# A change to a kernel

A Trainium2 kernel in Tile. Each change is traced through the code before it is run; then its result is given, and at the end why.

## The inputs

From the reference program:

~~~python
D_MODEL = 1024
BATCH = 1
SEQ = 1024
DEPTH = 1
DEC_BATCH = 8
DEC_SEQ = 1
PAST_LEN = 8192
PAGE_SIZE = 128
N_HEADS = 8
HEAD_DIM_K = 128
HEAD_DIM_V = 128
QK_DIM = N_HEADS * HEAD_DIM_K
V_DIM = N_HEADS * HEAD_DIM_V
QKV_DIM = 2 * QK_DIM + V_DIM
SHORT_CONV = 4
CHUNK = 64
CONF_DIM = D_MODEL // 2
CONF_CONV = 31
D_FF = 2816
FFN_CONV = 3
IN_COLS = QKV_DIM + V_DIM + 2 * N_HEADS + 2 * CONF_DIM + 2 * D_MODEL
NORM_EPS = 1e-6
kernel_name = "hybrid_gated_deltanet_conformer_convffn_step"
_first_inputs = setup_inputs
_narrow_inputs = setup_inputs
~~~

The reference program's inputs, by name, type and shape:

~~~text
x_prompt: float32 [1, 1024, 1024]
x_sample: float32 [8, 1, 1024]
state_delta: float32 [1, 8, 8, 128, 128]
state_qkv_conv: float32 [1, 8, 3, 3072]
state_conf_conv: float32 [1, 8, 30, 512]
state_ffn_conv: float32 [1, 8, 2, 5632]
norm_mix_w: float32 [1, 1024]
w_in: float32 [1, 1024, 7184]
conv_qkv_w: float32 [1, 4, 3072]
a_log: float32 [1, 8]
dt_bias: float32 [1, 8]
delta_norm_w: float32 [1, 128]
w_o_delta: float32 [1, 1024, 1024]
conf_conv_w: float32 [1, 31, 512]
conf_conv_b: float32 [1, 512]
conf_ln_w: float32 [1, 512]
conf_ln_b: float32 [1, 512]
w_o_conf: float32 [1, 512, 1024]
w_out: float32 [1, 1024, 1024]
norm_ffn_w: float32 [1, 1024]
w_up: float32 [1, 1024, 5632]
ffn_conv_w: float32 [1, 3, 5632]
ffn_conv_b: float32 [1, 5632]
w_down: float32 [1, 2816, 1024]
norm_final_w: float32 [1024]
~~~

## The kernel

This version passes the check below. Parts that the changes do not touch are left out, as marked.

~~~python
from contextlib import ExitStack
import numpy as np
import concourse.bass as bass
import concourse.tile as tile
from concourse import mybir
F32 = mybir.dt.float32
F32R = mybir.dt.float32r
I32 = mybir.dt.int32
AF = mybir.ActivationFunctionType
ALU = mybir.AluOpType
PSUM = bass.MemoryType.PSUM
DRAM = bass.MemoryType.DRAM
P = 128
D = 1024
KT = D // P
T = 1024
NB = 8
NT = T + NB
TH = 344
NTH = 3
NH = 8
NC = T // P
HB = 32
CONF = 512
CI = CONF // P
CW = 31
SC = 4
FF = 2816
NF = FF // P
FW = 3
EPS = 1e-6
MAGIC = 1597463007.0
# ... lines 33 to 37 left out
C_MEAN = C_X0 + 256
C_N = C_MEAN + 128
# ... lines 40 to 42 left out
C_ALL = C_SUF + 128
IN_SHAPES = dict(
# ... lines 45 to 47 left out
    const=(P, C_ALL), cqw=(P, NH, 3, SC), ccw=(P, CI, CW), ccv=(P, 3, CI), cfw=(P, 2 * NF, FW), cfb=(P, 2 * NF),
    nrm=(P, 3, KT), dnw=(P, 1), bab=(16, 1), alog=(1, NH),
# ... lines 50 to 55 left out
def body(tc, I, O):
    nc = tc.nc
    top = ExitStack()
    R = dict(reuse_waits="tile")
    def mul(out, a, b):
        nc.vector.tensor_tensor(out=out, in0=a, in1=b, op=ALU.mult)
    def add(out, a, b):
        nc.vector.tensor_tensor(out=out, in0=a, in1=b, op=ALU.add)
    def sub(out, a, b):
        nc.vector.tensor_tensor(out=out, in0=a, in1=b, op=ALU.subtract)
    def stt(out, a, s, b, op0, op1):
        nc.vector.scalar_tensor_tensor(out=out, in0=a, scalar=s, in1=b, op0=op0, op1=op1)
    def split(hi, lo, x):
        nc.scalar.copy(hi, x)
        sub(lo, x, hi.bitcast(F32))
    with top:
        top.enter_context(tc.manual_schedule(engines={mybir.EngineType.PE}))
        dram = top.enter_context(tc.tile_pool(name="dram", bufs=1, space=DRAM))
        cp = top.enter_context(tc.tile_pool(name="const", bufs=1, side="left", **R))
        wp = top.enter_context(tc.tile_pool(name="wp", bufs=2, side="left", **R))
        ap = top.enter_context(tc.tile_pool(name="act", bufs=1, side="left", **R))
        mmp = top.enter_context(tc.tile_pool(name="mmp", bufs=2, space=PSUM, **R))
        const = cp.tile([P, C_N], F32, name="const")
        ident = const[:, C_ID:C_ID + P]
        ones = cp.tile([P, P], F32, name="ones")
        nc.vector.memset(ones, 1.0)
        M1 = const[:, C_M1:C_M1 + P]
        M2 = const[:, C_M2:C_M2 + P]
        X0c = const[:, C_X0:C_X0 + 256]
        meanm = const[:, C_MEAN:C_MEAN + P]
        nrm = cp.tile([P, 3, KT], F32, name="nrm")
        th = [(t * TH, TH, TH if t < 2 else T - 2 * TH) for t in range(NTH)]
        def rsqrt(out, x, pool, shape, iters=3):
            t = pool.tile(shape, F32, tag="rs_t", name="rs_t")
            nc.vector.tensor_scalar(out=out.bitcast(I32), in0=x.bitcast(I32), scalar1=-0.5, scalar2=MAGIC,
                                    op0=ALU.mult, op1=ALU.add)
            for _ in range(iters):
# ... lines 93 to 113 stand in the diff
                wlist += [I["wga"][h - 1], I["wga"][h]]
            else:
                wlist += [I["wb"][h // 2], I["wa"][h // 2]]
            if h > 0:
                wlist.append(I["wz"][h - 1])
            wlist += [I["wk"][h], I["wq"][h], I["wv"][h]]
        wlist.append(I["wz"][NH - 1])
# ... lines 121 to 126 stand in the diff
            lo = pool.tile([P, kt, P], F32R, tag=ltag, name="wlo", bufs=bufs)
# ... lines 128 to 138 stand in the diff
                wstate["ready"].append(load_w(wlist[wstate["i"]], wp))
                wstate["i"] += 1
            return wstate["ready"].pop(0)
        bg = []
        def tick():
            for job in list(bg):
                if job["wait"] > 1:
                    job["wait"] -= 1
                    continue
                try:
                    job["wait"] = int(2 * (next(job["gen"]) or 1))
# ... lines 150 to 157 stand in the diff
            while not job["done"]:
                tick()
        def gemm(ps, w, rhs, kt, sel=None):
            wh, wl = w
            rh, rl = rhs
            parts = ((wh, rh), (wl, rh), (wh, rl))
# ... lines 164 to 170 stand in the diff
                                 stop=k == kt - 1 and i == 2)
                if n % 4 == 3:
                    tick()
        def mmtile():
            return mmp.tile([P, TH], F32, tag="mm", name="mm")
        cst = ExitStack()
        cf = cst.enter_context(tc.tile_pool(name="conf", bufs=1, side="left", **R))
        hhi = [ap.tile([P, KT, TH], F32R, tag=f"ahi{t}", name=f"hhi{t}") for t in range(NTH)]
# ... lines 179 to 197 stand in the diff
                nc.tensor.matmul(rb[:, o:o + n], r[0:n, j:j + 1].to_broadcast([n, P]), ident[0:n, 0:n],
                                 start=True, stop=True)
            return rb[:, 0:w]
        cqw = cp.tile([P, NH, 3, SC], F32, name="cqw")
        ccw = cp.tile([P, CI, CW], F32, name="ccw")
        ccv = cp.tile([P, 3, CI], F32, name="ccv")
        dnw = cp.tile([P, 1], F32, name="dnw")
        bab = cp.tile([16, 1], F32, name="bab")
        alog = cp.tile([P, NH], F32, name="alog")
        d_gc = dram.tile([2, NH * NC, P], F32, name="d_gc")
        d_dec = dram.tile([2, NB, NH], F32, name="d_dec")
        d_og = dram.tile([2, NH, P, T], F32, name="d_og")
        d_c = dram.tile([CI, P, T], F32, name="d_c")
        d_ga = dram.tile([KT, P, NT], F32, name="d_ga")
        d_gb = dram.tile([KT, P, NT], F32, name="d_gb")
        d_ch = dram.tile([2, CI, P, NT], F32, name="d_ch")
# ... lines 214 to 222 left out
        sgp = hs.enter_context(tc.tile_pool(name="sgp", bufs=4, side="right", **R))
        hstk = ExitStack()
        flags = dict()
        Xs = []
        hp = hstk.enter_context(tc.tile_pool(name="hp", bufs=1, side="right", **R))
        pst = hs.enter_context(tc.tile_pool(name="pst", bufs=3, space=PSUM, **R))
        psc = hs.enter_context(tc.tile_pool(name="psc", bufs=1, space=PSUM, **R))
        qpo = hp.tile([P, 24, SC - 1], F32, name="qpo")
        cpo = cf.tile([P, CI, CW - 1], F32, name="cpo")
        tt = hp.tile([P, NC, P], F32, name="tt")
# ... lines 233 to 239 stand in the diff
                ((hp, "zT", 2), (hp, "zT", 2), (hp, "pt", 2), (hp, "kt", 1))
# ... lines 241 to 329 stand in the diff
            cum = hp.tile([P, 3, P], F32, tag="kt", name="cum")
            nc.sync.dma_start(cum.rearrange("p a b -> p (a b)"), I["const"][:, C_TRI:C_ALL])
            tri, mid, suf = cum[:, 0], cum[:, 1], cum[:, 2]
            def carve(*sh):
                n = int(np.prod(sh))
# ... lines 335 to 337 left out
            btp = trp()
            btv = btp[:, 0:144].rearrange("p (c e) -> p c e", e=16)
            for c in range(NC):
                nc.tensor.transpose(btv[:, c, :], bas[:, c * P:(c + 1) * P], ident[0:16, 0:16])
            nc.tensor.transpose(btv[0:NB, NC, :], bas[:, T:NT], ident[0:16, 0:16])
            yield 2
            bt = carve(NC + 1, 16)
            nc.vector.memset(bt[:, NC, :], 0.0)
            nc.vector.tensor_copy(bt[:, 0:NC, :], btv[:, 0:NC, :])
            nc.vector.tensor_copy(bt[0:NB, NC, :], btv[0:NB, NC, :])
# ... lines 348 to 354 stand in the diff
            nc.scalar.activation(e, ab, AF.Exp, scale=-1.0)
            nc.vector.tensor_scalar(out=s, in0=e, scalar1=2.0, scalar2=None, op0=ALU.add)
            nc.vector.reciprocal(out=s2, in_=s)
            mul(s, e, s2)
            mul(s2, s, s)
            nc.vector.tensor_scalar(out=pl, in0=s2, scalar1=1.0 / 17, scalar2=None, op0=ALU.mult)
            for d in (15, 13, 11, 9, 7, 5, 3):
                stt(pl, pl, 1.0 / d, s2, ALU.add, ALU.mult)
            stt(pl, pl, 1.0, s, ALU.add, ALU.mult)
            nc.vector.tensor_scalar(out=e, in0=al, scalar1=0.0, scalar2=None, op0=ALU.max)
            stt(pl, pl, 2.0, e, ALU.mult, ALU.add)
            stt(g, pl, -1.0, ng.unsqueeze(1).to_broadcast(sh), ALU.mult, ALU.mult)
# ... lines 367 to 378 left out
            for i, src in enumerate((gcc, gam)):
                rp = trp()
                nc.tensor.transpose(rp[0:NG, 0:P], src.rearrange("p h c -> p (h c)"), ident)
                gr = carve(P)[0:NG]
# ... lines 383 to 392 left out
        def qkv_tile(h, j, dst, sq):
            w = cqw[:, h, j, :]
            raws = []
            def ev(t, ps, t0, n, npr):
                raw = hp.tile([P, SC - 1 + TH], F32, tag="raw", name="raw", bufs=2)
# ... lines 398 to 408 left out
                for i in (2, 1, 0):
                    stt(d, raw[:, i:i + npr], w[:, i:i + 1], d, ALU.mult, ALU.add)
                nc.scalar.activation(d, d, AF.Silu)
            tiles3([(next_w(), ev)])
        def z_tile(h, dst):
            def ev(t, ps, t0, n, npr):
                nc.scalar.activation(dst[:, t0:t0 + npr], ps[:, 0:npr], AF.Silu)
                if t == 2:
                    nc.scalar.activation(zdec[:, h, :], ps[:, npr:n], AF.Silu)
            tiles3([(next_w(), ev)])
        def glu_tiles(i):
            u = cf.tile([P, CW - 1 + T], F32, tag="u", name="u")
            stc = cf.tile([P, NB, CW], F32, tag="stc", name="stc")
# ... lines 422 to 438 stand in the diff
            nc.sync.dma_start(O["cs"][i], stc)
            acc = cf.tile([P, T], F32, tag="cacc", name="cacc")
            nc.scalar.activation(acc, u[:, CW - 1:CW - 1 + T], AF.Identity, bias=ccv[:, 0, i:i + 1],
                                 scale=ccw[:, i, CW - 1:CW])
            for j in range(CW - 1):
                for o in (0, 512):
                    stt(acc[:, o:o + 512], u[:, j + o:j + o + 512], ccw[:, i, j:j + 1], acc[:, o:o + 512], ALU.mult, ALU.add)
                    yield 1 + (j % 3 == 0)
            nc.sync.dma_start(d_c[i], acc)
            mul(stc, stc, ccw[:, i, :].unsqueeze(1).to_broadcast([P, NB, CW]))
            nc.vector.tensor_reduce(out=cdec[:, i, :], in_=stc, op=ALU.add, axis=mybir.AxisListType.X)
            nc.vector.tensor_scalar(out=cdec[:, i, :], in0=cdec[:, i, :], scalar1=ccv[:, 0, i:i + 1], scalar2=None,
                                    op0=ALU.add)
        CP = NT // 4
        def conf_norm():
            for q in range(4):
                t0 = q * CP
                c = cf.tile([P, CI, CP], F32, tag="u", name="c")
                scr = cf.tile([P, 3, CP], F32, tag="cacc", name="cscr")
                s, acc, sq = scr[:, 0], scr[:, 1], scr[:, 2]
                npr = min(CP, T - t0)
# ... lines 460 to 468 left out
                for i in range(CI):
                    sub(c[:, i, :], c[:, i, :], mp[:, 0:CP])
                    nc.scalar.activation(acc if i == 0 else sq, c[:, i, :], AF.Square)
                    if i:
                        add(acc, acc, sq)
                yield 9
                rb = yield from col_rsqrt_g(cf, trp, trp, acc, CP, 1.0 / CONF)
                for i in range(CI):
                    stt(c[:, i, :], c[:, i, :], ccv[:, 1, i:i + 1], rb, ALU.mult, ALU.mult)
                    nc.scalar.activation(c[:, i, :], c[:, i, :], AF.Silu, bias=ccv[:, 2, i:i + 1])
                    oh = cf.tile([P, CP], F32R, tag="stc" if i % 2 else "coh", name="chh")
                    ol = cf.tile([P, CP], F32R, tag="sb" if i % 2 else "col", name="cll")
                    split(oh, ol, c[:, i, :])
                    for x, v in enumerate((oh, ol)):
                        nc.sync.dma_start(d_ch[x, i, :, t0:t0 + CP], v.bitcast(F32))
                    yield
# ... lines 485 to 491 stand in the diff
            tiles3([(next_w(), gate_ev(dst))])
        cs = [slice(c * P, (c + 1) * P) for c in range(NC)]
        def sumsq(src, ss):
            for half in range(2):
                g = trp()
                gv = g.rearrange("p (c i) -> p c i", i=P)
                for i in range(4):
                    nc.tensor.transpose(gv[:, i, :], src[:, cs[half * 4 + i]], ident)
                for i in range(4):
                    c = half * 4 + i
                    jk = hp.tile([P, P], F32, tag="jk", name="jk")
                    nc.scalar.activation(jk, gv[:, i, :], AF.Square, accum_out=ss[:, c:c + 1])
                yield 2
        def delta_a(X):
            h, kT = X["h"], X["kT"]
# ... lines 507 to 512 left out
            sc = hp.tile([P, 4, NC], F32, tag="sc", name="sc", bufs=2)
            brk, c1, nc1g, rqs = [sc[:, i, :] for i in range(4)]
# ... lines 515 to 518 left out
            stt(nc1g, c1, -1.0, gam[:, h, :], ALU.mult, ALU.mult)
            while h > 0 and "qdone" not in Xs[h - 1]:
# ... lines 521 to 523 left out
            gr = hp.tile([P, NC, P], F32, tag="gr", name="gr")
            nc.sync.dma_start(gr.rearrange("p c i -> p (c i)"),
                              d_gc[0, h * NC:(h + 1) * NC].rearrange("c i -> (c i)").unsqueeze(0).broadcast_to([P, T]))
            yield 2
            while h > 0 and "dt" not in Xs[h - 1]:
                yield
            am = hp.tile([P, NC, P], F32, tag="am", name="am")
# ... lines 531 to 540 stand in the diff
                gv = g.rearrange("p (c i) -> p c i", i=P)
                for i in range(4):
                    c = half * 4 + i
                    nc.tensor.matmul(gv[:, i, :], kT[:, cs[c]], kT[:, cs[c]], start=True, stop=True)
                for i in range(4):
                    c = half * 4 + i
                    stt(am[:, c, :], gv[:, i, :], c1[:, c:c + 1], am[:, c, :], ALU.mult, ALU.mult)
                yield
            for b in range(4):
                nc.sync.dma_start(d_a[b].rearrange("c i j -> i c j"),
                                  am[HB * b:HB * (b + 1), :, HB * b:HB * (b + 1)])
# ... lines 552 to 572 left out
                nc.sync.dma_start(dt[HB * b:HB * (b + 1)].rearrange("p c r -> p (c r)"),
                                  d_x[:, b].rearrange("i c r -> i (c r)"))
            yield 14 if h == NH - 1 else 22 if h == 0 else 18
            X.update(dt=dt, d_x=d_x)
        def delta_q(X):
# ... lines 578 to 592 stand in the diff
            yield 3
            for half in range(2):
                g = trp()
                gv = g.rearrange("p (c i) -> p c i", i=P)
                for i in range(4):
                    c = half * 4 + i
                    nc.tensor.matmul(gv[:, i, :], kT[:, cs[c]], qT[:, cs[c]], start=True, stop=True)
                mul(pt[:, 4 * half:4 * half + 4, :], gv, pt[:, 4 * half:4 * half + 4, :])
                yield
            ss = hp.tile([P, NC], F32, tag="ss", name="ss")
            yield from sumsq(qT, ss)
            nc.vector.tensor_scalar(out=ss, in0=ss, scalar1=EPS, scalar2=None, op0=ALU.add)
# ... lines 605 to 611 stand in the diff
                yield
            am, pt = X["am"], X["pt"]
            brk, c1, nc1g, rqs = X["sc"]
            kt = hp.tile([P, NC, P], F32, tag="kt", name="kt")
            vs = hp.tile([P, NC, P], F32, tag="vs", name="vs")
            for src, dst, scl in ((vT, vs, brk), (kT, kt, eg[:, h, :])):
                for half in range(2):
                    g = trp()
                    gv = g.rearrange("p (c i) -> p c i", i=P)
                    for i in range(4):
                        nc.tensor.transpose(gv[:, i, :], src[:, cs[half * 4 + i]], ident)
# ... lines 623 to 635 left out
            zs = hp.tile([P, NC, HB], F32, tag="zs", name="zs")
            xs = hp.tile([P, NC, HB], F32, tag="xs", name="xs")
            ev, odd = (slice(0, 32), slice(64, 96)), (slice(32, 64), slice(96, 128))
# ... lines 639 to 663 left out
            t1 = hp.tile([64, NC, 64], F32, tag="zs", name="t1")
            z2 = hp.tile([64, NC, 64], F32, tag="xs", name="z2")
# ... lines 666 to 682 left out
            for c in range(NC):
                if c > 0:
                    pk = psc.tile([P, P], F32, tag="ch", name="pk")
# ... lines 686 to 714 left out
        def delta_c(X):
            h, oo, ms, rqs = X["h"], X["oo"], X["ms"], X["sc"][3]
# ... lines 717 to 719 left out
            x = hp.tile([P, NC], F32, tag="fx", name="fx")
# ... lines 721 to 733 left out
            for qr in range(4):
# ... lines 735 to 739 left out
                og = oo[:, 2 * qr:2 * qr + 2, :].rearrange("p c i -> p (c i)")
# ... lines 741 to 807 left out
        def decode_end():
            X = Xs[NH - 1]
# ... lines 810 to 814 left out
            ps3 = trp()
# ... lines 816 to 824 left out
        def og_load():
            slots = (("Sb", "vb"), ("zT", "kT"), ("qT", "pt"), ("gr", "ab"), ("am", "vT"), ("kt", "vs"), ("tt", "kT"),
                     ("qT", "pt"))
            X, W = Xs[NH - 1], Xs[NH - 2]
            ready = (lambda: "dec" in X, lambda: "done" in W and "zT" in X, lambda: "chained" in W,
                     lambda: "qdone" in X and "dt" in X, lambda: "merged" in X) + (lambda: "chained" in X,) * 3
            for h in range(NH):
                while not ready[h]():
                    yield
                for i, og in enumerate((oghi, oglo)):
# ... lines 835 to 841 stand in the diff
                split(oghi[h][:, T:NT], oglo[h][:, T:NT], ogd[:, h, :])
            flags["og"] = True
        jb = []
        def chain_b():
            for h in range(NH):
                while len(Xs) <= h:
                    yield
                yield from delta_b(Xs[h])
# ... lines 850 to 862 stand in the diff
            if h % 2:
                gate(d_ga[h - 1])
                gate(d_ga[h])
            else:
                if conv:
                    finish(conv)
                u, stc = glu_tiles(h // 2)
                conv = spawn(conf_conv(h // 2, u, stc))
            if h == 0:
                spawn(chain_b())
            if h > 0:
                wait_x(h - 3, "done")
# ... lines 875 to 880 left out
            kT = hp.tile([P, T], F32, tag="kT", name="kT", bufs=2)
            qkv_tile(h, 1, kT, sq_)
            X = dict(h=h, kT=kT)
            ja = spawn(delta_a(X))
            qT = hp.tile([P, T], F32, tag="qT", name="qT", bufs=2)
# ... lines 886 to 896 left out
        wait_x(NH - 3, "done")
# ... lines 898 to 902 left out
        def conf_tail():
            while not conv["done"]:
                yield
            yield from conf_norm()
        cj = spawn(conf_tail())
        for m in range(KT):
            gate(d_gb[m])
        while not ("og" in flags and "done" in Xs[NH - 1]):
            tick()
        mhi = [ap.tile([P, KT, TH], F32R, tag=f"ahi{t}", name=f"mhi{t}") for t in range(NTH)]
        mlo = [ap.tile([P, KT, TH], F32R, tag=f"alo{t}", name=f"mlo{t}") for t in range(NTH)]
        c0st = ExitStack()
        chi, clo = [None] * NTH, [None] * NTH
        def load_c0():
# ... lines 917 to 923 stand in the diff
                v[t] = [og[k][:, 0:TH] for k in range(CI * (t - 1), CI * t)]
                for k in range(CI):
                    (nc.sync if t == 1 else nc.sync).dma_start(v[t][k].bitcast(F32), d_ch[i, k, :, t * TH:(t + 1) * TH])
        for m in range(KT):
            w = next_w()
            for t, (t0, n, npr) in enumerate(th):
                sa = sgp.tile([P, TH], F32, tag="sg", name="sga")
# ... lines 931 to 938 stand in the diff
            if m == KT - 2:
                finish(cj)
                cst.close()
                load_c0()
        sas = (("raw", 2), ("zs", 1), ("raw", 2), ("xs", 1))
        for m in range(KT):
            w = next_w()
            for t, (t0, n, npr) in enumerate(th):
                sg = sgp.tile([P, TH], F32, tag="sg", name="sgb")
                nc.sync.dma_start(sg, d_gb[m, :, t0:t0 + TH])
                g, bufs = sas[(NTH * m + t) % 4]
                sa = hp.tile([P, TH], F32, tag=g, name="sa", bufs=bufs)
# ... lines 951 to 959 stand in the diff
        fst = ExitStack()
        rp_ = fst.enter_context(tc.tile_pool(name="res", bufs=1, side="right", **R))
        x1 = [rp_.tile([P, KT, TH], F32, name=f"x1_{t}") for t in range(NTH)]
        nsp = fst.enter_context(tc.tile_pool(name="nsp", bufs=1, side="right", **R))
        mm2 = fst.enter_context(tc.tile_pool(name="mm2", bufs=4, space=PSUM, **R))
        psn2 = fst.enter_context(tc.tile_pool(name="psn2", bufs=1, space=PSUM, **R))
        alt = dict(i=0)
# ... lines 967 to 974 left out
        def sq_acc(t, src, m, key):
# ... lines 976 to 978 left out
            else:
                sq = nsp.tile([P, TH], F32, tag="nsq", name="nsq", bufs=2)
# ... lines 981 to 983 left out
        op_ = ost.enter_context(tc.tile_pool(name="op", bufs=2, side="right", **R))
        wo = [None] * KT
        h2hi, h2lo = [None] * NTH, [None] * NTH
        def norm2(t):
            yield 3
            rb = yield from col_rsqrt_g(nsp, psc_, psb_, nacc[t], TH, 1.0 / D)
# ... lines 990 to 999 left out
        for t, (t0, n, npr) in enumerate(th):
            for m in range(KT):
                if t == 0 and m + 1 < KT:
                    load_wo(m + 1)
                xs = op_.tile([P, TH], F32, tag="xs", name="xs")
# ... lines 1005 to 1028 left out
        def up_mm(i, raw, acc):
            nc.gpsimd.memset(raw[:, 0:FW - 1], 0.0)
            def ev(t, ps, t0, n, npr):
                nc.scalar.copy(raw[:, FW - 1 + t0:FW - 1 + t0 + npr], ps[:, 0:npr])
                nc.scalar.activation(acc[:, t0:t0 + npr], ps[:, 0:npr], AF.Identity, bias=cfb[:, i:i + 1],
                                     scale=cfw[:, i, 2:3])
# ... lines 1035 to 1037 left out
        def up_taps(i, raw, acc, lo=0, hi=T):
# ... lines 1039 to 1082 left out
        def up_last(f):
# ... lines 1084 to 1086 left out
            def act(t):
                lo, hi, end = t * TH, min((t + 1) * TH, T), (t + 1) * TH
# ... lines 1089 to 1093 left out
            for t in range(NTH):
# ... lines 1095 to 1098 left out
                if t == 0:
                    wh = ap.tile([P, 2, KT, P], F32R, tag="ahi0", name="wdh")
                    wl = ap.tile([P, 2, KT, P], F32R, tag="alo0", name="wdl")
                    for i in range(2):
                        wd[f - 1 + i] = split_w(I["wdn"][f - 1 + i], wh[:, i], wl[:, i])
                elif t == 1:
                    yh[f] = ap.tile([P, NT], F32R, tag="ahi1", name="yh")
                    yl[f] = ap.tile([P, NT], F32R, tag="alo1", name="yl")
                    act(0)
                    act(1)
                else:
                    act(2)
        def get_wd(g):
            for f in range(G * g, G * g + G):
                wd[f] = load_w(I["wdn"][f], fp_, "wdh", "wdl", 2)
        def down_mt(fs, m, t):
            t0 = t * TH
            ps = mmtile2()
            n, last = 0, 3 * len(fs) - 1
            for f in fs:
                whm, wlm = wd[f][0][:, m, :], wd[f][1][:, m, :]
                for w, y in ((whm, yh), (whm, yl), (wlm, yh)):
                    nc.tensor.matmul(ps, w, y[f][:, t0:t0 + TH], start=n == 0, stop=n == last)
                    n += 1
            add(x1[t][:, m, :], x1[t][:, m, :], ps)
        NGR = NF // G
        for g in range(NGR - 1):
            up_pair(G * g)
            up_pair(G * g + 1)
            if g > 0:
                for m in range(KT):
                    for t in range(NTH):
                        down_mt((G * g - 2, G * g - 1), m, t)
            get_wd(g)
        up_pair(NF - 2)
        up_last(NF - 1)
        nc.sync.dma_start(O["fp"], fpo)
        nc.sync.dma_start(O["fs"], stf)
        def final(t):
            t0, n, _ = th[t]
            yield 1
            rb = yield from col_rsqrt_g(nsp, psc_, psb_, nacc[t], TH, 1.0 / D, 2)
# ... lines 1141 to 1146 stand in the diff
                down_mt(range(NF - 4, NF), m, t)
                sq_acc(t, x1[t][:, m, :], m, "nf")
            fj = spawn(final(t))
        finish(fj)
        fst.close()
def _const():
    c = np.zeros((P, C_ALL), np.float32)
    i = np.arange(P)
    c[:, C_ID:C_ID + P] = np.eye(P)
# ... lines 1156 to 1158 left out
    x0 = np.zeros((P, HB, 8), np.float32)
    for p in range(P):
        for s in range(8):
            x0[p, 4 * s + p // HB, s] = 1.0
    c[:, C_X0:C_X0 + 256] = x0.reshape(P, 256)
# ... lines 1164 to 1168 left out
def _layout(a):
# ... lines 1170 to 1183 left out
    d = dict(
# ... lines 1185 to 1189 left out
        const=_const(),
# ... lines 1191 to 1193 left out
        nrm=np.stack([chan(a["norm_mix_w"][0]), chan(a["norm_ffn_w"][0]), chan(a["norm_final_w"])], 1),
        dnw=a["delta_norm_w"][0][:, None],
        bab=np.concatenate([np.zeros(8, np.float32), a["dt_bias"][0]])[:, None], alog=a["a_log"],
# ... lines 1197 to 1205 left out
def _unlayout(r):
# ... lines 1207 to 1216 left out
    qs = r["qs"].transpose(1, 2, 0, 3, 4).reshape(P, 24, NB, SC)
# ... lines 1218 to 1227 left out
def kernel(**inputs):
# ... lines 1229 to 1232 left out
    ins = {k: nc.dram_tensor("in_" + k, a.shape, F32, kind="ExternalInput").ap() for k, a in arrays.items()}
# ... lines 1234 to 1238 left out
~~~

## The check

Each version is built for the chip and then run in the instruction-level simulator with its race detector on. The run must end, and the outputs must be finite and agree with the reference within bounds. A version can fail by a data race, a semaphore race, a deadlock, NaN or inf, wrong values, a read of memory that it has not written, or a refusal by the build. The simulator fills memory that was never written with NaN and refuses most reads of bytes that still belong to an earlier tile. Tile gives a tile its slot at its first write; tiles of one tag take their slots in the order in which the code first writes them, while other ready work may be reordered; a deadlock over slots is found when the kernel is built. The race detector takes semaphore waits and drains, with what follows from them, as order. Queue order serves between TensorE's matmuls and transposes, except in the row-tile case below; on another engine it does not order a compute instruction's write after an earlier compute instruction's read, whatever the distance. It also counts as data races, when nothing orders them, two engines on one PSUM bank and 32-partition quadrant, reads included; two matmuls from different row tiles of one tiling mode into one bank and quadrant; and two Pool instructions in which different Q7 cores both read or both write the same 16 partitions, the cores being counted from each operand's start partition. A wait on an engine's compute instruction covers its earlier compute instructions. Most reads of SBUF or PSUM bytes last written under another tensor's name are refused, padding included.

## Change 1, to the kernel above

~~~diff
--- before.py
+++ after.py
@@ -93,21 +93,6 @@
                 mul(t, out, out)
                 stt(t, t, -0.5, x, ALU.mult, ALU.mult)
                 stt(out, t, 1.5, out, ALU.add, ALU.mult)
-        def wide_rsqrt(ps, scale, r, x, t):
-            halves = (slice(0, TH // 2), slice(TH // 2, TH))
-            for v in halves:
-                nc.vector.tensor_scalar(out=x[:, v], in0=ps[:, v], scalar1=scale, scalar2=EPS, op0=ALU.mult,
-                                        op1=ALU.add)
-            for v in halves:
-                nc.vector.tensor_scalar(out=r[:, v].bitcast(I32), in0=x[:, v].bitcast(I32), scalar1=-0.5,
-                                        scalar2=MAGIC, op0=ALU.mult, op1=ALU.add)
-            for _ in range(3):
-                for v in halves:
-                    mul(t[:, v], r[:, v], r[:, v])
-                for v in halves:
-                    stt(t[:, v], t[:, v], -0.5, x[:, v], ALU.mult, ALU.mult)
-                for v in halves:
-                    stt(r[:, v], t[:, v], 1.5, r[:, v], ALU.add, ALU.mult)
         wlist = [I["wba"]]
         for h in range(NH):
             if h % 2:
@@ -121,6 +106,7 @@
         for src in ("wgb", "wod", "woc"):
             wlist += [I[src][m] for m in range(KT)]
         wstate = dict(i=0, ready=[], n=len(wlist))
+        weng = dict(e=nc.gpsimd)
         def load_w(src, pool, htag="whi", ltag="wlo", bufs=3):
             kt = src.shape[1]
             hi = pool.tile([P, kt, P], F32R, tag=htag, name="whi", bufs=bufs)
@@ -128,11 +114,11 @@
             return split_w(src, hi, lo)
         def split_w(src, hi, lo):
             kt = src.shape[1]
-            with ExitStack():
-                for k in range(0, kt, 4):
-                    raw = wp.tile([P, 4, P], F32, tag="wraw", name="wraw")
-                    nc.sync.dma_start(raw, src[:, k:k + 4, :])
-                    split(hi[:, k:k + 4], lo[:, k:k + 4], raw)
+            for k in range(0, kt, 4):
+                raw = wp.tile([P, 4, P], F32, tag="wraw", name="wraw")
+                nc.sync.dma_start(raw, src[:, k:k + 4, :])
+                nc.scalar.copy(hi[:, k:k + 4], raw)
+                weng["e"].tensor_tensor(out=lo[:, k:k + 4], in0=raw, in1=hi[:, k:k + 4].bitcast(F32), op=ALU.subtract)
             return hi, lo
         def next_w():
             while wstate["i"] < wstate["n"] and len(wstate["ready"]) < 3:
@@ -150,8 +136,8 @@
                 except StopIteration:
                     job["done"] = True
                     bg.remove(job)
-        def spawn(gen):
-            job = dict(gen=gen, wait=1, done=False)
+        def spawn(gen, wait=1):
+            job = dict(gen=gen, wait=wait, done=False)
             bg.append(job)
             return job
         def finish(job):
@@ -164,7 +150,7 @@
             if sel is None:
                 seq = [(k, i) for k in range(kt) for i in range(3)]
             else:
-                seq = [(k, i) for i in sel for k in range(kt)]
+                seq = [(k, i) for k in range(kt) for i in sel]
             for n, (k, i) in enumerate(seq):
                 lhs, r = parts[i]
                 nc.tensor.matmul(ps, lhs[:, k, :], r(k), start=k == 0 and i == 0,
@@ -179,19 +165,23 @@
         hlo = [ap.tile([P, KT, TH], F32R, tag=f"alo{t}", name=f"hlo{t}") for t in range(NTH)]
         def hrhs(t):
             return (lambda k: hhi[t][:, k, :]), (lambda k: hlo[t][:, k, :])
-        def col_rsqrt_g(pool, ps1, ps2, acc, w, scale, wait=4):
+        def col_rsqrt_g(pool, ps1, ps2, acc, w, scale, wait=4, urgent=False):
             nj = -(-w // P)
             cols = [(j, j * P, min(P, w - j * P)) for j in range(nj)]
             ps = ps1()
-            r = pool.tile([P, nj], F32, tag="nrm_r", name="nrm_r")
-            x = pool.tile([P, nj], F32, tag="nrm_x", name="nrm_x")
+            r = pool.tile([P, nj], F32, tag="nrm_r", name="nrm_r", bufs=2)
+            x = pool.tile([P, nj], F32, tag="nrm_x", name="nrm_x", bufs=2)
             nc.vector.memset(x, 1.0)
+            parts = acc if isinstance(acc, list) else [acc]
             for j, o, n in cols:
-                nc.tensor.matmul(ps[0:n, j:j + 1], acc[:, o:o + n], ones[:, 0:1], start=True, stop=True)
-            for j, o, n in cols:
-                nc.vector.tensor_scalar(out=x[0:n, j:j + 1], in0=ps[0:n, j:j + 1], scalar1=scale, scalar2=EPS,
-                                        op0=ALU.mult, op1=ALU.add)
-            rsqrt(r, x, pool, [P, nj])
+                for i, a in enumerate(parts):
+                    nc.tensor.matmul(ps[0:n, j:j + 1], a[:, o:o + n], ones[:, 0:1], start=i == 0,
+                                     stop=i == len(parts) - 1)
+            with tc.high_priority() if urgent else ExitStack():
+                for j, o, n in cols:
+                    nc.vector.tensor_scalar(out=x[0:n, j:j + 1], in0=ps[0:n, j:j + 1], scalar1=scale, scalar2=EPS,
+                                            op0=ALU.mult, op1=ALU.add)
+                rsqrt(r, x, pool, [P, nj])
             yield wait
             rb = ps2()
             for j, o, n in cols:
@@ -233,7 +223,7 @@
         nc.gpsimd.memset(tt, 0.0)
         def trp():
             return pst.tile([P, 512], F32, tag="tr", name="tr")
-        def load_x(t):
+        def load_x(t, between={}):
             t0 = t * TH
             slots = ((hp, "vs", 1), (hp, "am", 1), (hp, "vb", 1), (hp, "oo", 1)), \
                 ((hp, "vT", 1), (hp, "ab", 1), (hp, "gr", 1), (hp, "Sb", 1)), \
@@ -241,89 +231,140 @@
             xs_ = [p.tile([P, 2, TH], F32, tag=g, name="xt", bufs=b) for p, g, b in slots[t]]
             for k in range(0, KT, 2):
                 nc.sync.dma_start(xs_[k // 2], I["xT"][k:k + 2, :, t0:t0 + TH].rearrange("k p t -> p k t"))
+                if k in between:
+                    between[k]()
             return [xs_[k // 2][:, k % 2, :] for k in range(KT)]
-        def apply1(t, xk, rb):
+        def apply1(t, xk, rb, pk=()):
             for k in range(KT):
                 stt(xk[k], xk[k], nrm[:, 0, k:k + 1], rb, ALU.mult, ALU.mult)
                 nc.scalar.copy(hhi[t][:, k, :], xk[k])
             for k in range(KT):
-                sub(hlo[t][:, k, :], xk[k], hhi[t][:, k, :].bitcast(F32))
-        def sq_sum(xk):
-            acc = hp.tile([P, TH], F32, tag="kT", name="acc", bufs=2)
+                ins = (nc.gpsimd if k in pk else nc.vector).tensor_tensor(
+                    out=hlo[t][:, k, :], in0=xk[k], in1=hhi[t][:, k, :].bitcast(F32), op=ALU.subtract)
+            return ins
+        last = {}
+        def norm1(t, xk, acc, wait):
+            if wait:
+                yield wait
+            rb = yield from col_rsqrt_g(hp, trp, trp, acc, TH, 1.0 / D, 4, True)
+            last[t] = apply1(t, xk, rb, () if t == 1 else (2, 4, 6))
+        w0, w1, w2 = [[wp.tile([P, KT, P], F32R, tag=g, name=g, bufs=3) for g in ("whi", "wlo")] for _ in range(3)]
+        raw0 = [wp.tile([P, 4, P], F32, tag="wraw", name="wraw") for _ in range(2)]
+        raw1 = cf.tile([P, KT, P], F32, tag="cacc", name="raw1")
+        raw2 = hp.tile([P, KT, P], F32, tag="kT", name="raw2", bufs=2)
+        acc1, acc2 = [hp.tile([P, 2, TH], F32, tag="kT", name="accs", bufs=2)[:, i, :] for i in range(2)]
+        acc0 = hp.tile([P, TH], F32, tag="xs", name="acc0")
+        sqt = [hp.tile([P, TH], F32, tag="raw", name="sq", bufs=2) for _ in range(2)]
+        qs = [hp.tile([P, 2, TH], F32, tag="qT", name="sq", bufs=2) for _ in range(2)]
+        sqt += [qs[0][:, 0, :], qs[0][:, 1, :], qs[1][:, 0, :]]
+        acc1b = qs[1][:, 1, :]
+        def raw_load(i):
+            return lambda: nc.sync.dma_start(raw0[i], wlist[0][:, 4 * i:4 * i + 4, :])
+        def sq_add(acc, x, first, eng=nc.gpsimd):
+            if first:
+                nc.scalar.activation(acc, x, AF.Square)
+                return
+            sq = sqt.pop(0)
+            sqt.append(sq)
+            nc.scalar.activation(sq, x, AF.Square)
+            eng.tensor_tensor(out=acc, in0=acc, in1=sq, op=ALU.add)
+        def split_h(w, raw, i):
+            split(w[0][:, 4 * i:4 * i + 4], w[1][:, 4 * i:4 * i + 4], raw)
+        with tc.manual_schedule(engines={mybir.EngineType.DVE, mybir.EngineType.Activation}):
+            dmy = hp.tile([P, 1], F32, tag="fx", name="dmy")
+            nc.scalar.activation(dmy, ones[:, 0:1], AF.Silu)
+            nc.scalar.dma_start(nrm, I["nrm"])
+            x0 = load_x(0, {0: raw_load(0), 4: raw_load(1)})
+            nc.sync.dma_start(raw1, wlist[1])
+            x1_ = load_x(1)
+            nc.sync.dma_start(raw2, wlist[2])
+            nc.sync.dma_start(const, I["const"][:, 0:C_N])
+            x2_ = load_x(2)
             for k in range(KT):
-                if k == 0:
-                    nc.scalar.activation(acc, xk[k], AF.Square)
-                else:
-                    sq = hp.tile([P, TH], F32, tag="qT", name="sq", bufs=2)
-                    nc.scalar.activation(sq, xk[k], AF.Square)
-                    nc.gpsimd.tensor_tensor(out=acc, in0=acc, in1=sq, op=ALU.add)
-            return acc
-        def norm1(t, xk, acc, wait):
-            yield wait
-            rb = yield from col_rsqrt_g(hp, trp, trp, acc, TH, 1.0 / D)
-            apply1(t, xk, rb)
-        with tc.manual_schedule(engines={mybir.EngineType.DVE, mybir.EngineType.Activation}):
-            x0 = load_x(0)
-            raw0 = [wp.tile([P, 4, P], F32, tag="wraw", name="wraw") for _ in range(2)]
+                nc.scalar.activation(hhi[0][:, k, :], x0[k], AF.Copy, scale=nrm[:, 0, k:k + 1])
+                stt(hlo[0][:, k, :], x0[k], nrm[:, 0, k:k + 1], hhi[0][:, k, :].bitcast(F32), ALU.mult, ALU.subtract)
+                if k in (1, 5):
+                    split_h(w0, raw0[k // 4], k // 4)
+                if k % 2:
+                    sq_add(acc0, x0[k - 1], k == 1)
+                    sq_add(acc0, x0[k], False)
             for i in range(2):
-                nc.sync.dma_start(raw0[i], wlist[0][:, 4 * i:4 * i + 4, :])
-            nc.sync.dma_start(nrm, I["nrm"])
-            nc.sync.dma_start(const, I["const"][:, 0:C_N])
-            x1_, x2_ = load_x(1), load_x(2)
-            sp0 = trp()[:, 0:TH]
-            for k in range(0, KT, 2):
-                s0 = hp.tile([P, TH], F32, tag="qT", name="s0", bufs=2)
-                s1 = hp.tile([P, TH], F32, tag="raw", name="s1", bufs=2)
-                nc.scalar.activation(s0, x0[k], AF.Square)
-                mul(s1, x0[k + 1], x0[k + 1])
-                add(s0, s0, s1)
-                nc.tensor.matmul(sp0, ones, s0, start=k == 0, stop=k == KT - 2)
-            w0 = [wp.tile([P, KT, P], F32R, tag=g, name=g, bufs=3) for g in ("whi", "wlo")]
+                split_h(w1, raw1[:, 4 * i:4 * i + 4], i)
+            for k in range(4):
+                sq_add(acc1, x1_[k], k == 0)
+                sq_add(acc1b, x1_[4 + k], k == 0, nc.vector)
             for i in range(2):
-                split(w0[0][:, 4 * i:4 * i + 4], w0[1][:, 4 * i:4 * i + 4], raw0[i])
-            wstate["ready"].append(w0)
-            wstate["i"] = 1
-            acc1 = sq_sum(x1_)
-            rb0 = hp.tile([P, TH], F32, tag="zs", name="rb0")
-            wide_rsqrt(sp0, 1.0 / D, rb0, hp.tile([P, TH], F32, tag="xs", name="rs0"),
-                       hp.tile([P, TH], F32, tag="raw", name="rs0", bufs=2))
-            for k in range(KT):
-                stt(x0[k], x0[k], nrm[:, 0, k:k + 1], rb0, ALU.mult, ALU.mult)
-                nc.scalar.copy(hhi[0][:, k, :], x0[k])
-            wstate["ready"].append(load_w(wlist[1], wp))
-            wstate["i"] = 2
-            for k in range(KT):
-                sub(hlo[0][:, k, :], x0[k], hhi[0][:, k, :].bitcast(F32))
-            acc2 = sq_sum(x2_)
+                nc.scalar.copy(w2[0][:, 4 * i:4 * i + 4], raw2[:, 4 * i:4 * i + 4])
+                nc.gpsimd.tensor_tensor(out=w2[1][:, 4 * i:4 * i + 4], in0=raw2[:, 4 * i:4 * i + 4],
+                                        in1=w2[0][:, 4 * i:4 * i + 4].bitcast(F32), op=ALU.subtract)
+            wstate["ready"] += [w0, w1, w2]
+            wstate["i"] = 3
         for tl, nm in ((bab, "bab"), (cqw, "cqw"), (ccw, "ccw"), (ccv, "ccv"), (dnw, "dnw")):
-            nc.gpsimd.dma_start(tl, I[nm])
-        nc.gpsimd.dma_start(alog, I["alog"].broadcast_to([P, NH]))
-        nj = [spawn(norm1(1, x1_, acc1, 1)), spawn(norm1(2, x2_, acc2, 8))]
+            nc.sync.dma_start(tl, I[nm])
+        nc.sync.dma_start(alog, I["alog"].broadcast_to([P, NH]))
         NG = NH * NC
         bcol = hp.tile([P, NH, NC], F32, name="bcol")
         gcc = hp.tile([P, NH, NC], F32, name="gcc")
         gam = hp.tile([P, NH, NC], F32, name="gam")
         eg = hp.tile([P, NH, NC], F32, name="eg")
         gl = hp.tile([P, NH, NC], F32, name="gl")
-        def tiles3(todo, hook=None):
+        def tiles3(todo):
             for t in range(NTH):
-                if hook:
-                    hook(t)
-                for i, (w, ev) in enumerate(todo):
-                    if w is None:
-                        todo[i] = (next_w(), ev)
-                        w = todo[i][0]
-                    if hook and t == 0 and i < 2:
-                        ps = (mmtile(), ps) if i else mmtile()
-                        gemm(ps[0] if i else ps, w, hrhs(t), KT, (0, 1))
-                        if i:
-                            for j in range(2):
-                                gemm(ps[1 - j], todo[j][0], hrhs(t), KT, (2,))
-                                todo[j][1](t, ps[1 - j], *th[t])
-                        continue
+                for w, ev in todo:
                     ps = mmtile()
                     gemm(ps, w, hrhs(t), KT)
                     ev(t, ps, *th[t])
+        def first_tiles(evs):
+            rb0 = hp.tile([P, TH], F32, tag="zs", name="rb0")
+            ws = []
+            nj = {}
+            def norm0():
+                rb = yield from col_rsqrt_g(hp, trp, trp, acc0, TH, 1.0 / D, 4, True)
+                nc.scalar.copy(rb0, rb)
+            def renorm0():
+                yield 6
+                with tc.issue_after(last[2].ins):
+                    apply1(0, x0, rb0, (2, 4, 6))
+            for t in range(NTH):
+                if t:
+                    finish(nj[t])
+                ps = []
+                for i in range(2):
+                    if t == 0:
+                        ws.append(next_w())
+                    ps.append(mmtile())
+                    gemm(ps[i], ws[i], hrhs(t), KT, (0, 1))
+                if t == 0:
+                    n0 = norm0()
+                    next(n0)
+                for i in range(2):
+                    gemm(ps[i], ws[i], hrhs(t), KT, (2,))
+                if t:
+                    for i in range(2):
+                        evs[i](t, ps[i], *th[t])
+                    ps3 = mmtile()
+                else:
+                    for k in range(KT):
+                        sq_add(acc2, x2_[k], k == 0)
+                    n1 = norm1(1, x1_, [acc1, acc1b], 0)
+                    next(n1)
+                    nj[1] = spawn(n1, 5)
+                    ws.append(next_w())
+                    ps3 = trp()[:, 0:TH]
+                if t == 0:
+                    for _ in n0:
+                        pass
+                    for i in range(2):
+                        evs[i](t, ps[i], *th[t], rb0)
+                gemm(ps3, ws[2], hrhs(t), KT)
+                if t == 0:
+                    nj[2] = spawn(norm1(2, x2_, acc2, 2))
+                evs[2](t, ps3, *th[t], rb0 if t == 0 else None)
+                if t == 1:
+                    finish(nj[2])
+                    nj[0] = spawn(renorm0())
+            finish(nj[0])
+            weng["e"] = nc.vector
         def beta_alpha(bas):
             scr = hp.tile([P, T], F32, tag="vs", name="scr")
             used = dict(n=0)
@@ -348,7 +389,8 @@
             sh = [P, NC + 1, NH]
             be, ab, e, s, s2, pl, g = [carve(NC + 1, NH) for _ in range(7)]
             ng = carve(NH)
-            nc.scalar.activation(be, bt[:, :, 0:NH], AF.Sigmoid)
+            nc.scalar.activation(be, bt[:, :, 0:NH], AF.Tanh, scale=0.5)
+            nc.vector.tensor_scalar(out=be, in0=be, scalar1=0.5, scalar2=0.5, op0=ALU.mult, op1=ALU.add)
             al = bt[:, :, NH:16]
             nc.scalar.activation(ng, alog, AF.Exp)
             stt(ab, al, -1.0, al, ALU.mult, ALU.max)
@@ -422,17 +464,26 @@
             nc.sync.dma_start(stc, I["sconf"][i])
             nc.gpsimd.memset(u[:, 0:CW - 1], 0.0)
             sbs = {}
-            def ev_b(t, ps, t0, n, npr):
+            def ev_b(t, ps, t0, n, npr, rb=None):
                 sbs[t] = cf.tile([P, TH], F32, tag="sb", name="sb")
-                nc.scalar.activation(sbs[t], ps, AF.Sigmoid)
-            def ev_a(t, ps, t0, n, npr):
+                if rb is not None:
+                    mul(sbs[t], ps, rb)
+                    ps = sbs[t]
+                nc.scalar.activation(sbs[t], ps, AF.Tanh, scale=0.5)
+                if rb is None:
+                    nc.gpsimd.tensor_scalar(out=sbs[t], in0=sbs[t], scalar1=0.5, scalar2=0.5, op0=ALU.mult, op1=ALU.add)
+            def ev_a(t, ps, t0, n, npr, rb=None):
+                if rb is not None:
+                    stt(sbs[t], sbs[t], 1.0, rb, ALU.add, ALU.mult)
+                    stt(u[:, CW - 1 + t0:CW - 1 + t0 + npr], ps[:, 0:npr], 0.5, sbs[t][:, 0:npr], ALU.mult, ALU.mult)
+                    return
                 mul(u[:, CW - 1 + t0:CW - 1 + t0 + npr], ps[:, 0:npr], sbs[t][:, 0:npr])
                 if t == 2:
                     mul(stc[:, :, CW - 1], ps[:, npr:n], sbs[t][:, npr:n])
             if i:
                 tiles3([(next_w(), ev_b), (next_w(), ev_a)])
             else:
-                tiles3([(None, ev_ba), (None, ev_b), (None, ev_a)], norm_hook)
+                first_tiles((ev_ba, ev_b, ev_a))
             nc.gpsimd.tensor_copy(cpo[:, i, :], u[:, T:T + CW - 1])
             return u, stc
         def conf_conv(i, u, stc):
@@ -485,7 +536,7 @@
         def gate_ev(dst):
             def ev(t, ps, t0, n, npr):
                 sg = sgp.tile([P, TH], F32, tag="sg", name="sg")
-                nc.scalar.activation(sg, ps, AF.Sigmoid)
+                nc.scalar.activation(sg, ps, AF.Tanh, scale=0.5)
                 nc.scalar.dma_start(dst[:, t0:t0 + n], sg)
             return ev
         def gate(dst):
@@ -531,10 +582,17 @@
             for c in range(NC):
                 stt(am[:, c, :], gr[:, c, :], gcc[:, h, c:c + 1], M1, ALU.subtract, ALU.max)
                 if c % 2:
-                    yield
-            for v in (am[:, 0:4], am[:, 4:8]):
-                nc.scalar.activation(v, v, AF.Exp, scale=-1.0)
-            X.update(gr=gr, am=am, sc=(brk, c1, nc1g, rqs))
+                    yield 0.5
+            pt = hp.tile([P, NC, P], F32, tag="pt", name="pt", bufs=2)
+            for c in range(NC):
+                stt(pt[:, c, :], gr[:, c, :], gcc[:, h, c:c + 1], M2, ALU.subtract, ALU.min)
+                if c % 2:
+                    yield 0.5
+            amf, ptf = (d.rearrange("p c i -> p (c i)") for d in (am, pt))
+            first = nc.scalar.activation(amf, amf, AF.Exp, scale=-1.0)
+            with tc.issue_after(first.ins):
+                nc.scalar.activation(ptf, ptf, AF.Exp)
+            X.update(gr=gr, am=am, pt=pt, sc=(brk, c1, nc1g, rqs))
             yield 4
             for half in range(2):
                 g = trp()
@@ -578,15 +636,8 @@
             h, kT, qT = X["h"], X["kT"], X["qT"]
             while "gr" not in X:
                 yield
-            gr = X["gr"]
+            pt = X["pt"]
             brk, c1, nc1g, rqs = X["sc"]
-            pt = hp.tile([P, NC, P], F32, tag="pt", name="pt", bufs=2)
-            for c in range(NC):
-                stt(pt[:, c, :], gr[:, c, :], gcc[:, h, c:c + 1], M2, ALU.subtract, ALU.min)
-                if c % 2:
-                    yield
-            for v in (pt[:, 0:4], pt[:, 4:8]):
-                nc.scalar.activation(v, v, AF.Exp)
             gr2 = hp.tile([P, NC, P], F32, tag="gr", name="gr2")
             nc.sync.dma_start(gr2.rearrange("p c i -> p (c i)"),
                               d_gc[1, h * NC:(h + 1) * NC].rearrange("c i -> (c i)").unsqueeze(0).broadcast_to([P, T]))
@@ -605,7 +656,7 @@
             rsqrt(rqs, ss, hp, [P, NC])
             nc.vector.tensor_scalar(out=rqs, in0=rqs, scalar1=QS, scalar2=None, op0=ALU.mult)
             mul(qT, qT, gr2.rearrange("p c i -> p (c i)"))
-            X.update(pt=pt, qdone=True)
+            X.update(qdone=True)
         def delta_b(X):
             h, kT, qT, vT = X["h"], X["kT"], X["qT"], X["vT"]
             while "qdone" not in X:
@@ -835,7 +886,7 @@
                     g = slots[h][i]
                     og[h] = hp.tile([P, NT], F32R, tag=g, name="og", bufs=2 if g in ("zT", "kT", "qT", "pt") else 1)
                     if h < NH - 1:
-                        nc.gpsimd.dma_start(og[h][:, 0:T].bitcast(F32), d_og[i, h])
+                        nc.sync.dma_start(og[h][:, 0:T].bitcast(F32), d_og[i, h])
             while "ogd" not in flags:
                 yield
             for h in range(NH):
@@ -850,13 +901,14 @@
         def wait_x(h, key):
             while h >= 0 and key not in Xs[h]:
                 tick()
-        def norm_hook(t):
-            if t > 0:
-                finish(nj[t - 1])
         conv = None
         bas = hp.tile([16, NT], F32, tag="pt", name="bas", bufs=2)
-        def ev_ba(t, ps, t0, n, npr):
-            nc.scalar.activation(bas[:, t0:t0 + n], ps[0:16, :], AF.Identity, bias=bab)
+        def ev_ba(t, ps, t0, n, npr, rb=None):
+            d, src = bas[:, t0:t0 + n], ps[0:16, :]
+            if rb is not None:
+                mul(d, src, rb[0:16])
+                src = d
+            nc.scalar.activation(d, src, AF.Identity, bias=bab)
             if t == NTH - 1:
                 jb.append(spawn(beta_alpha(bas)))
         for h in range(NH):
@@ -917,7 +969,7 @@
             pool = c0st.enter_context(tc.tile_pool(name="c0", bufs=1, side="left", **R))
             for i, (v, nm) in enumerate(((chi, "chi"), (clo, "clo"))):
                 ct = pool.tile([P, CI, TH], F32R, name=nm)
-                nc.gpsimd.dma_start(ct.bitcast(F32), d_ch[i, :, :, 0:TH].rearrange("i p t -> p i t"))
+                nc.sync.dma_start(ct.bitcast(F32), d_ch[i, :, :, 0:TH].rearrange("i p t -> p i t"))
                 v[0] = [ct[:, k, :] for k in range(CI)]
         def load_c(t):
             for i, (v, og) in enumerate(((chi, oghi), (clo, oglo))):
@@ -931,8 +983,8 @@
                 nc.sync.dma_start(sa, d_ga[m, :, t0:t0 + n])
                 ps = mmtile()
                 gemm(ps, w, ((lambda k: oghi[k][:, t0:t0 + TH]), (lambda k: oglo[k][:, t0:t0 + TH])), KT)
-                mul(sa, ps, sa)
-                nc.gpsimd.dma_start(d_ga[m, :, t0:t0 + n], sa)
+                stt(sa, sa, 1.0, ps, ALU.add, ALU.mult)
+                nc.sync.dma_start(d_ga[m, :, t0:t0 + n], sa)
                 if m == KT - 1 and t == 0:
                     load_c(1)
                     load_c(2)
@@ -951,9 +1003,10 @@
                 nc.sync.dma_start(sa, d_ga[m, :, t0:t0 + TH])
                 ps = mmtile()
                 gemm(ps, w, ((lambda k: chi[t][k]), (lambda k: clo[t][k])), CI)
-                mul(sg, ps, sg)
+                stt(sg, sg, 1.0, ps, ALU.add, ALU.mult)
                 add(sg, sg, sa)
-                split(mhi[t][:, m, :], mlo[t][:, m, :], sg)
+                nc.scalar.activation(mhi[t][:, m, :], sg, AF.Copy, scale=0.5)
+                stt(mlo[t][:, m, :], sg, 0.5, mhi[t][:, m, :].bitcast(F32), ALU.mult, ALU.subtract)
         hstk.close()
         c0st.close()
         hs.close()
@@ -1141,6 +1194,8 @@
             for m in range(KT):
                 stt(x1[t][:, m, :], x1[t][:, m, :], nrm[:, 2, m:m + 1], rb, ALU.mult, ALU.mult)
                 nc.sync.dma_start(O["y"][m, :, t0:t0 + n], x1[t][:, m, :])
+                if t < 2 and m % 1 == 0:
+                    yield 1
         for t, (t0, n, npr) in enumerate(th):
             for m in range(KT):
                 tick()
~~~

### Trace

1. The hunks in order.
   - `wide_rsqrt` is removed, and its `zs`/`xs`/`raw` scratch with it.
   - `split_w`: the subtract moves to `weng["e"]`, Pool at first; tag `wraw`.
   - `spawn` gains `wait`; `gemm` with `sel` loops k outside i.
   - `col_rsqrt_g`: accumulator lists, `bufs=2` for `nrm_r`/`nrm_x`, high priority.
   - `load_x`, `apply1`, `norm1` and the start block: new tiles under `kT`, `qT`, `raw`, `xs`, `cacc`, `fx`; tile 0 goes in unnormalised.
   - `first_tiles` replaces the hook; PSUM from `mm` (2) and `tr` (3).
   - Sigmoid becomes Tanh in `beta_alpha`, the GLU and the gates, with 0.5 folded in later.
   - `pt` moves from `delta_q` to `delta_a`.
   - Several DMAs move from Pool to SP.
   - `final` gains `if t < 2 and m % 1 == 0: yield 1`.

2. `gemm` with `sel`. For (0, 1), n=0 is (k=0, i=0), so start is set; n=15 is (7, 1) with no stop. For (2,), n=7 is (7, 2), which stops. Does a second start clear the first group? The two open groups are two `mm` tiles, each padded to its own bank. This closes.

3. `col_rsqrt_g` with two parts. Column j runs start (i=0), then stop (i=1), before column j+1. The next start in that bank clears bits, not data, as the Trainium skill's PSUM page says, and no later matmul adds to an old column. This closes.

4. Tag `kT`, 2 slots, three tiles: `raw2`, then the tile under `acc1`, then the tile under `acc2`. `acc2` is first written in `first_tiles`, after the copies and Pool subtracts that read `raw2`. Its slot comes from `raw2`, whose readers are all earlier. The sizes, 688 and 1024 floats, fit the tag's 1024. `qs` and `sqt` each fill their two slots exactly.

5. PSUM in `first_tiles`, t=0. `mm` holds `ps[0]` and `ps[1]` until the evacuations. `tr` is taken by norm0's sums, norm1's sums, norm0's `rb`, then `ps3` in the first slot. `n0` is exhausted before `gemm(ps3)`, so that slot is free. `nj[1]` has wait 5 and resumes on the fifth of `ps3`'s six ticks, writing another bank. No cycle appears.

6. Does `beta_alpha`'s `scr` (tag `vs`, one slot) take the slot of x0 before `apply1(0, ...)` uses it? `renorm0` is spawned at the end of t=1. Its first tick sets wait 12, ticks 2 to 12 bring it to 1, and tick 13 runs it. At t=2 the four partial gemms give 4+4+2+2 = 12 ticks, then `ev_ba` spawns `beta_alpha`. Tick 13 falls in `gemm(ps3)`, and `renorm0` stands earlier in `bg`. So `apply1(0)` is emitted first, and this closes.

7. Arithmetic for t=0. `hhi` holds x·nrm, and the evacuation multiplies by `rb0`: `bas` = ps·rb + bias; `sb` = tanh(ps·rb/2); then (sb+1)·rb times 0.5·ps. That is a·sigmoid(b). For the gates, (tanh+1)·ps is twice the gated value, in both `d_ga` and `sg`, and `mhi`/`mlo` apply 0.5 once. The values agree.

8. Pool operands: `lo`, `hlo`, `acc` and `sbs` are all SBUF and start at partition 0, so each Q7 core keeps its own partitions. Pool has no PSUM operand.

9. `pt` in `delta_a`: x2 and `bas` hold the two slots first. Head 0 takes x2's after `norm1(2)`; head 1 takes `bas`'s after `beta_alpha`. Head 2 needs `pt` of head 0; the waits before the `kT` and `qT` tiles are among lines left out, so nothing is decided here. The consumers on DVE and ACT may be reordered.

10. `final`. The loop runs `tick()`, `down_mt`, `sq_acc` for m=0..7, then `fj = spawn(final(t))`. After the loop stands only `finish(fj)`, which ticks until the job of t=2 is done. Does that also drain the jobs of t=0 and t=1, now that they yield eight more times? A yield of 1 sets `wait` to 2, so the job runs every second tick. Ticks are counted from the spawn of `final(0)`; t=1 gives 1 to 8, t=2 gives 9 to 16.
    - `final(0)`: tick 1 yields 1; tick 3 does the sums and yields 2 (wait 4); tick 7 emits m=0; then m at 7+2m, m=7 at tick 21; done at 23.
    - `final(1)`, spawned after tick 8: 9, 11, then m=0 at tick 15, m=4 at 23, m=7 due at 29.
    - `final(2)`, spawned after tick 16: 17, 19, then tick 23 emits all eight m with no yield and ends.

11. On tick 23 `fj["done"]` turns true. `bg` still holds `final(1)`, which has just emitted m=4. `finish` returns, `fst.close()` follows, and the next printed line is `def _const()`. Does another tick exist? `down_mt` is printed and has none. `sq_acc` and `mmtile2` are partly left out, but nothing printed ticks there. Before the change each final job emitted its whole m loop in one resume, at ticks 7, 15 and 23, so all were finished by then.

12. The consequence: `O["y"][m, :, 344:688]` for m=5, 6, 7 has no DMA at all. No other printed line writes `O["y"]`. Those output bytes are never written, and the simulator holds NaN there.

13. Weighing. The startup rework closes on slots, PSUM and arithmetic; the `pt` move rests partly on lines left out. The lost tail of `final(1)` depends on tick counts at build time, so it is the same on every schedule. The build has no reason to refuse it and the run ends normally. The expected failure is non-finite values in `y`, with wrong finite values as the alternative if output memory starts otherwise.

Verdict before the run: it produces NaN or inf (chance of passing: 6 in 100).

### Result

The version produced NaN or inf.

~~~text
output 0 (1, 1024, 1024): relative error nan (under 2e-2 is asked for); farthest at (0, 344, 640): nan for -26.781999588012695; 132096 of 1048576 elements are not finite
output 1 (8, 1, 1024): relative error 2.203e-06 (under 2e-2 is asked for); farthest at (3, 0, 290): 24.651325225830078 for 24.650894165039062
output 2 (1, 1, 8, 128, 128): relative error 6.918e-06 (under 2e-2 is asked for); farthest at (0, 0, 4, 125, 29): 2.6690311431884766 for 2.6690943241119385
output 3 (1, 1, 3, 3072): relative error 3.241e-07 (under 2e-2 is asked for); farthest at (0, 0, 0, 1346): -3.744964361190796 for -3.7449707984924316
output 4 (1, 1, 30, 512): relative error 4.064e-07 (under 2e-2 is asked for); farthest at (0, 0, 16, 280): 8.653730392456055 for 8.65372371673584
output 5 (1, 1, 2, 5632): relative error 1.329e-06 (under 2e-2 is asked for); farthest at (0, 0, 0, 3522): 37.22393798828125 for 37.224098205566406
output 6 (1, 8, 8, 128, 128): relative error 8.805e-07 (under 2e-2 is asked for); farthest at (0, 4, 5, 50, 44): 5.060434341430664 for 5.060427188873291
output 7 (1, 8, 3, 3072): relative error 4.053e-07 (under 2e-2 is asked for); farthest at (0, 0, 2, 3061): 11.191972732543945 for 11.191986083984375
output 8 (1, 8, 30, 512): relative error 3.370e-07 (under 2e-2 is asked for); farthest at (0, 3, 29, 89): -4.745669841766357 for -4.745660781860352
output 9 (1, 8, 2, 5632): relative error 1.476e-06 (under 2e-2 is asked for); farthest at (0, 3, 1, 3118): -39.15745544433594 for -39.15769577026367
~~~

## Trying a fix

Steps 10 to 12 found it. The 132096 non-finite elements are 3 * 128 * 344, the unwritten m=5, 6, 7 of `final(1)`; (0, 344, 640) is that block's first corner, 640 being 5 * 128. The repair must drain every `final` job before `fst.close()`.

~~~diff
--- before.py
+++ after.py
@@ -1197,4 +1197,5 @@
                 if t < 2 and m % 1 == 0:
                     yield 1
+        fj = []
         for t, (t0, n, npr) in enumerate(th):
             for m in range(KT):
@@ -1202,6 +1203,7 @@
                 down_mt(range(NF - 4, NF), m, t)
                 sq_acc(t, x1[t][:, m, :], m, "nf")
-            fj = spawn(final(t))
-        finish(fj)
+            fj.append(spawn(final(t)))
+        for job in fj:
+            finish(job)
         fst.close()
 def _const():
~~~

Finishing `final(1)` brings its m=5, 6, 7 at ticks 25, 27 and 29, and the yields stay. The risk is that `final(2)` asks for its `rb` at tick 23, before those last reads of the older one. `final(1)` did the same at tick 15 while `final(0)` still had m=5 to 7 to emit, and that built and ran with finite values. All other outputs already agree, so a pass is very likely. Chance of passing: 94 in 100.

The patched version passed the check.

The pass confirms that the dropped tail of `final(1)` was the whole fault and that `final(2)` may take its `rb` before the last reads of the older one (the patched version was not run on a chip). The definition of `psb_`, from which `rb` comes, is among the lines left out, so whether the two `rb` tiles share a slot is not shown. The patch cures the fault: the missing stores now enter the program. It gives up no yield. Ticking until `bg` is empty before `fst.close()` would be another place, untested.

## Why change 1 failed

The deciding rule is the code's own job loop: a generator emits only what ticks drive it to, and `finish` ticks until the one job it is given is done. The NaN is the simulator's fill of unwritten memory.

The passing kernel has the same lone `finish(fj)`; there each job emitted its whole store loop in one resume. A chip would be harmed too: the failing program holds no DMA for those outputs.

The trace in hindsight. Steps 10 to 12 decided it, and they hold. Step 11 left open whether the unprinted part of `sq_acc` or `mmtile2` ticks; the exact count in the message is what no further tick would give. Step 9 rested on left-out waits before the `kT` and `qT` tiles; the failing run ended with the other nine outputs within bounds, and the patched version passed, which settles that doubt for the simulator. The trace named no second fault, and the patched version showed none.

To carry over. When a yield is added to a background generator, count its ticks against every drain: a `finish` on the last spawned job does not drain an earlier one that now ends after it.
